# A change to a kernel

A Trainium2 kernel in raw Bass. Each change is traced through the code before it is run; then its result is given, and at the end why.

## The inputs

From the reference program:

~~~python
D_MODEL = 1024
BATCH = 1
SEQ = 1024
DEPTH = 1
DEC_BATCH = 8
DEC_SEQ = 1
PAST_LEN = 1024
PAGE_SIZE = 128
HEAD_DIM = 64
N_HEADS = 8
N_KV_HEADS = 2
GQA_GROUP = N_HEADS // N_KV_HEADS
WINDOW = 128
D_ATTN = N_HEADS * HEAD_DIM
D_KV = N_KV_HEADS * HEAD_DIM
D_LRU = 256
N_LRU_BLOCKS = 4
LRU_BLOCK = D_LRU // N_LRU_BLOCKS
LRU_CONV = 4
LRU_C = 8.0
D_SC = 256
SC_CONV = 3
D_MIX = D_ATTN + D_LRU + D_SC
D_IN = D_ATTN + 2 * D_KV + 2 * D_LRU + 3 * D_SC
D_FF = 2816
FFN_CONV = 3
EPS = 1e-6
kernel_name = "hymba_style_swa_rglru_shortconv_decoder_step"
_drawn_inputs = setup_inputs
def setup_inputs(seed: int = 0) -> dict:
    key = jax.random.key(seed)
    ks = jax.random.split(key, 32)
    nrm = jax.random.normal
    f32 = jnp.float32
    win = min(WINDOW, PAST_LEN)
    u = jax.random.uniform(ks[20], (DEPTH, D_LRU), f32, 0.9, 0.999)
    s = u ** (1.0 / LRU_C)
    lam = jnp.log(s) - jnp.log1p(-s)
    return {
        "x_prompt": nrm(ks[0], (BATCH, SEQ, D_MODEL), f32),
        "x_sample": nrm(ks[1], (DEC_BATCH, DEC_SEQ, D_MODEL), f32),
        "cache_k": nrm(ks[2], (DEPTH, DEC_BATCH, win, N_KV_HEADS, HEAD_DIM), f32),
        "cache_v": nrm(ks[3], (DEPTH, DEC_BATCH, win, N_KV_HEADS, HEAD_DIM), f32),
        "state_rglru": 0.5 * nrm(ks[4], (DEPTH, DEC_BATCH, D_LRU), f32),
        "state_lru_conv": 0.5 * nrm(ks[5], (DEPTH, DEC_BATCH, LRU_CONV - 1, D_LRU), f32),
        "state_sconv": 0.5 * nrm(ks[6], (DEPTH, DEC_BATCH, SC_CONV - 1, D_SC), f32),
        "state_ffn_conv": 0.5 * nrm(ks[7], (DEPTH, DEC_BATCH, FFN_CONV - 1, 2 * D_FF), f32),
        "g_mix": 1.0 + 0.02 * nrm(ks[8], (DEPTH, D_MODEL), f32),
        "w_in": nrm(ks[9], (DEPTH, D_MODEL, D_IN), f32) * D_MODEL ** -0.5,
        "sinks": 0.5 * nrm(ks[10], (DEPTH, N_HEADS), f32),
        "lru_conv_w": nrm(ks[11], (DEPTH, LRU_CONV, D_LRU), f32) * LRU_CONV ** -0.5,
        "lru_conv_b": 0.01 * nrm(ks[12], (DEPTH, D_LRU), f32),
        "lru_wa": nrm(ks[13], (DEPTH, N_LRU_BLOCKS, LRU_BLOCK, LRU_BLOCK), f32) * LRU_BLOCK ** -0.5,
        "lru_ba": 0.01 * nrm(ks[14], (DEPTH, D_LRU), f32),
        "lru_wi": nrm(ks[15], (DEPTH, N_LRU_BLOCKS, LRU_BLOCK, LRU_BLOCK), f32) * LRU_BLOCK ** -0.5,
        "lru_bi": 0.01 * nrm(ks[16], (DEPTH, D_LRU), f32),
        "lru_lambda": lam,
        "sc_conv_w": nrm(ks[17], (DEPTH, SC_CONV, D_SC), f32) * SC_CONV ** -0.5,
        "g_out": 1.0 + 0.02 * nrm(ks[18], (DEPTH, D_MIX), f32),
        "w_out": nrm(ks[19], (DEPTH, D_MIX, D_MODEL), f32) * D_MIX ** -0.5,
        "g_ffn": 1.0 + 0.02 * nrm(ks[21], (DEPTH, D_MODEL), f32),
        "w_up": nrm(ks[22], (DEPTH, D_MODEL, 2 * D_FF), f32) * D_MODEL ** -0.5,
        "ffn_conv_w": nrm(ks[23], (DEPTH, FFN_CONV, 2 * D_FF), f32) * FFN_CONV ** -0.5,
        "w_down": nrm(ks[24], (DEPTH, D_FF, D_MODEL), f32) * D_FF ** -0.5,
        "g_final": 1.0 + 0.02 * nrm(ks[25], (D_MODEL,), f32),
    }
def setup_inputs(seed=0):
    import zlib
    import numpy as np
    out = dict(_drawn_inputs(seed))
    spreads = {}
    factors = {'sinks': 8.0,
     'lru_ba': 8.0,
     'lru_bi': 8.0,
     'g_out': 29.919,
     'g_final': 21.907,
     'g_ffn': 7.19}
    for name, (base, spread) in spreads.items():
        noise = np.random.default_rng([zlib.crc32(name.encode()), seed]).standard_normal(out[name].shape)
        drawn = base * np.exp(spread * noise) if base else spread * noise
        out[name] = __import__('jax').numpy.asarray(drawn.astype(out[name].dtype))
    for name, factor in factors.items():
        out[name] = (out[name] * factor).astype(out[name].dtype)
    return out
~~~

## The kernel

This version passes the check below. Parts that the changes do not touch are left out, as marked.

~~~python
from contextlib import ExitStack
import numpy as np
import concourse.bass as bass
from concourse import mybir
F32 = mybir.dt.float32
F32R = mybir.dt.float32r
ALU = mybir.AluOpType
ACT = mybir.ActivationFunctionType
P = 128
D = 1024
KD = D // P
SEQ = 1024
NS = 8
T = SEQ + NS
NT = 3
TW = T // NT
LAST = TW - NS
HD = 64
G = 2
HG = 4
WIN = 128
# ... lines 22 to 30 left out
Z_SLOTS = 16
OUT_SLOT0 = Z_SLOTS
# ... lines 33 to 38 left out
K_SLOT, LX_SLOTS, LG_SLOTS, V_SLOT, Q_SLOT0, SC_SLOTS, SU_SLOTS, SB_SLOT0 = 0, (1, 3), (2, 4), 5, 6, (10, 12), (11, 13), 14
Z_BLOCK = (0, 6, 7, 8, 9, 1, 2, 3, 4, 5, 10, 11, 13, 14, 12, 15)
FIRST_JOBS = tuple((s, t) for t in range(NT) for s in range(2))
FILL_JOB0 = NT * SC_SLOTS[0]
SB_JOB0 = NT * SB_SLOT0
X_SPLITS = NT * KD
OUT_JOB0 = NT * Z_SLOTS
FFN_JOB0 = OUT_JOB0 + NT * KD
# ... lines 47 to 54 stand in the diff
BLOCK_OF = (0, 2, 1, 3, 4, 5)
END_BLOCK_OF = (0, 1, 4, 5, 2, 3)
DOWN_SLOTS = (1, 3)
# ... lines 58 to 60 left out
def pe_tasks():
    after, order = {}, []
    def put(place, name, reader):
        after.setdefault(place, []).append(name)
        order.append((name, reader))
    for t, j in enumerate((3, 5, 7)):
        put(j, ("norm", "x", t), "A")
    put(20, ("v", 0), "V")
# ... lines 69 to 90 stand in the diff
    if s < 2:
        return FIRST_JOBS.index((s, NT - 1))
    if s < SB_SLOT0:
# ... lines 94 to 96 left out
    if s < FFN_SLOT0:
        return OUT_JOB0 + s - OUT_SLOT0
    if s < FFN_SLOT0 + 2:
        return FFN_JOB0 + 4 + s - FFN_SLOT0
    if s < LOOP_SLOT0:
# ... lines 102 to 107 stand in the diff
        return 2 + s - FFN_SLOT0
    return s % SPLIT
def split_before(s):
    return max((r for r in range(s) if split_of(r) == split_of(s)), default=None)
def z_job(j):
    if j < len(FIRST_JOBS):
        return FIRST_JOBS[j]
# ... lines 115 to 120 stand in the diff
    n = TASK[name]
    return sum(reader == ORDER[n][1] for _, reader in ORDER[: n + 1])
# ... lines 123 to 134 left out
def build(nc, dram, outs):
    ctx = ExitStack()
    with ctx:
# ... lines 138 to 141 left out
        x_sb = sb("x_sb", [P, KD, T])
        h_hi = sb("h_hi", [P, KD, T], F32R)
        h_lo = sb("h_lo", [P, KD, T], F32R)
# ... lines 145 to 151 left out
        zb = sb("zb", [P, 11, T])
        q_sb = zb[:, 0:HG, :]
        k_sb = zb[:, 4, :]
        v_tok = zb[:, 5, 0:SEQ].rearrange("p (n d) -> p n d", n=NB)
        b_out = [zb[:, 6 + c, :] for c in range(2)]
        c_out = [zb[:, 8 + c, :] for c in range(2)]
        rstd = zb[:, 10, :]
# ... lines 159 to 163 left out
        sq_x = [sq] + [zb_flat[:, o:o + KD * TW].rearrange("p (k t) -> p k t", k=KD) for o in (0, 5 * T)]
        sq_b = att[:, 0:2 * T].rearrange("p (c t) -> p c t", c=2)
        sq_a = att[:, 0:HG * TW].rearrange("p (k t) -> p k t", k=HG)
        sq_c = att[:, HG * TW:6 * TW].rearrange("p (k t) -> p k t", k=2)
# ... lines 168 to 175 left out
        gain_mix, gain_out, gain_ffn, gain_fin = (cut(KD) for _ in range(4))
# ... lines 177 to 180 left out
        sc_cw = cut(6).rearrange("p (c k) -> p c k", c=2)
# ... lines 182 to 200 left out
        s_max, s_nmax, s_esink, s_sum = (small[0:32, 40 + 2 * i:42 + 2 * i] for i in range(4))
        h_stage = sb("h_stage", [P, 2, NS + 1])
        lru_stage = sb("lru_stage", [P, 2, 3 + 3 * NS])
        sc_stage = sb("sc_stage", [P, 2, 2 + 2 * NS])
# ... lines 205 to 209 left out
            return flat[:, place[0] - n:place[0]]
        XP = SEQ + 3 + 4 * NS
# ... lines 212 to 218 stand in the diff
        gate_w = scratch(4 * P)
# ... lines 220 to 226 stand in the diff
        ck = c_out[0][:, 0:NS * WIN].rearrange("p (b k) -> p b k", b=NS)
        cv = c_out[1][:, 0:NS * P].rearrange("p (b d) -> p b d", b=NS)
# ... lines 229 to 231 left out
        s_sc = xc[0:32, 100:100 + 2 * (WIN + 1)].rearrange("p (g k) -> p g k", g=G)
# ... lines 233 to 240 left out
        psum = ctx.enter_context(nc.psum_tensor("psum", [P, 8 * 512], F32))
        job_ps = [psum[:, 512 * b:512 * b + TW] for b in range(3)]
# ... lines 243 to 252 left out
        x_back = [sem(f"x_back{m}") for m in range(KD)]
# ... lines 254 to 259 left out
        a_scaled, b_scaled = sem("a_scaled"), sem("b_scaled")
# ... lines 261 to 263 left out
        job_done, job_read = sem("job_done"), sem("job_read")
        task_done, read_a, read_v = sem("task_done"), sem("read_a"), sem("read_v")
# ... lines 266 to 273 left out
        s_ready, s_neg_ready, s_exp_done = sem("s_ready"), sem("s_neg_ready"), sem("s_exp_done")
        xc_ready, decay_ready, bx_ready, root_done, gelu_done = sem("xc_ready"), sem("decay_ready"), sem("bx_ready"), sem("root_done"), sem("gelu_done")
        att_ready, b_ready, c_ready, ab_ready, cm_ready = sem("att_ready"), sem("b_ready"), sem("c_ready"), sem("ab_ready"), sem("cm_ready")
        scratch_free = sem("scratch_free")
# ... lines 278 to 280 left out
        stage_ready, stored, kv_stored = sem("stage_ready"), sem("stored"), sem("kv_stored")
        def tile(t):
            return slice(t * TW, (t + 1) * TW)
# ... lines 284 to 287 left out
        def _(sp):
# ... lines 289 to 304 left out
            for s in range(2, Z_SLOTS):
                load_slot(s, Z_BLOCK[s])
                if s == 4:
                    sp.wait_ge(gate_zeroed, 1)
                    for b in range(4):
                        for w in range(2):
                            o = (b % 2) * HD
                            col = (w * 2 + b // 2) * P + o
                            sp.dma_start(gate_w[o:o + HD, col:col + HD], dram["gate_w"][w, b]).then_inc(gate_landed, 16)
                if s == 6:
                    sp.dma_start(ffn_st[:, :], dram["ffn_state"]).then_inc(state_landed, 16)
                    sp.dma_start(outs["k_old"], dram["k_keep"]).then_inc(stored, 16)
                    sp.dma_start(outs["v_old"], dram["v_keep"]).then_inc(stored, 16)
                if s == 9:
                    sp.wait_ge(job_read, NT * (V_SLOT + 1))
                    sp.dma_start(outs["k_new"], k_sb[:, SEQ - WIN:]).then_inc(kv_stored, 16)
                    sp.dma_start(outs["v_new"], vT[:, SEQ - WIN:]).then_inc(kv_stored, 16)
                if s == 10:
                    sp.wait_ge(b_ready, 2)
                    sp.dma_start(ck, dram["ck"]).then_inc(cache_landed, 16)
                    sp.dma_start(cv, dram["cv"]).then_inc(cache_landed, 16)
            for s in range(OUT_SLOT0, FFN_SLOT0 + RAW):
                if s - RAW >= OUT_SLOT0:
                    sp.wait_ge(w_lo2_ready, s - RAW - OUT_SLOT0 + 1)
# ... lines 329 to 339 stand in the diff
                        sp.dma_start(outs[nm], src[:, :, :]).then_inc(stored, 16)
            for s in range(FFN_SLOT0 + RAW, LOOP_SLOT0):
                load_slot(s, s - OUT_SLOT0)
            with sp.Fori(0, LOOPS) as i:
# ... lines 344 to 349 left out
            sp.wait_ge(act_split, NF + 2)
            sp.dma_start(outs["ffn_tail"], ffn_tail[:, :]).then_inc(stored, 16)
            sp.dma_start(outs["ffn_sample"], ffn_st[:, :]).then_inc(stored, 16)
            for n in range(4 * NT):
                t, m = n // 4, slice(n % 4 * 2, n % 4 * 2 + 2)
                sp.wait_ge(y_ready, n + 1)
# ... lines 356 to 359 left out
        def _(pool):
# ... lines 361 to 371 left out
            def lo(s, width=KD * P):
# ... lines 373 to 392 left out
        def _(act):
            link = Link(act, a_link)
            def hi(s, turn=None):
# ... lines 396 to 415 left out
            def square(src, dst):
                nc.scalar.activation(dst, src, ACT.Square).then_inc(sq_ready, 1)
            def root(name, dst, width):
                act.wait_ge(task_done, done_at(name))
                nc.scalar.activation(dst, (side_ps if name in SIDE else task_ps)[:, 0:TW], ACT.Sqrt, bias=eps[:, 0:1],
                                     scale=1.0 / width).then_inc(read_a, 1)
# ... lines 422 to 441 left out
            root(("norm", "x", 0), rstd[:, tile(0)], D)
            hi(2)
            root(("norm", "x", 1), rstd[:, tile(1)], D)
            hi(3)
            root(("norm", "x", 2), rstd[:, tile(2)], D)
# ... lines 447 to 449 left out
            def sigmoids(c, w):
                for t in range(NT):
                    act.wait_ge(gates_done, 6 * c + 3 * w + t + 1)
                    nc.scalar.activation((r_a, i_g)[w][:, tile(t)], gate_ps[t], ACT.Sigmoid,
                                         bias=(lru_ba, lru_bi)[w][:, c:c + 1]).then_inc(gates_read, 1)
# ... lines 455 to 484 left out
                root(("norm", "B", t), rstd_b[:, tile(t)], 2 * P)
            hi(10)
            def exps(u):
                act.wait_ge(neg_max_ready, u + 1)
                b, low = u % 2, WIN if u < G else 0
                for c in range(HG):
                    nc.scalar.activation(probs[b][:, c, low:], probs[b][:, c, low:], ACT.Exp,
                                         bias=neg_max[b][:, c:c + 1], accum_out=sums[b][:, c:c + 1])
                nc.scalar.activation(sink_exp[b], sink_exp[b], ACT.Exp).then_inc(exp_done, 1)
            def probs_t_copy(u):
                act.wait_ge(trans_done, u + 1)
                if u:
                    act.wait_ge(task_done, done_at(("pv", u - 1)))
# ... lines 498 to 522 stand in the diff
                act.wait_ge(job_done, SB_JOB0 + 2 * t + 2)
                for k in range(6):
# ... lines 525 to 540 stand in the diff
                    ins = nc.scalar.activation(h_hi[:, 6 + k, tile(t)], c_out[k][:, tile(t)], ACT.Copy)
                ins.then_inc(h_hi_ready, 1)
            def x2_hi(t, k0, k1):
                if k0 == 0:
                    act.wait_ge(job_done, OUT_JOB0 + KD * (t + 1))
                    if t:
                        act.wait_ge(task_done, done_at(("norm", "X", t - 1)))
                for k in range(k0, k1):
                    act.wait_ge(job_read, OUT_JOB0 + KD * t + k + 1)
                    nc.scalar.activation(h_hi[:, k, tile(t)], x_sb[:, k, tile(t)], ACT.Copy,
                                         scale=gain_ffn[:, k:k + 1]).then_inc(x2_hi_ready, 1)
                    if k > 2:
# ... lines 553 to 578 stand in the diff
                    root(("norm", "X", 0), rstd[:, tile(0)], D)
            root(("norm", "X", 1), rstd[:, tile(1)], D)
            x2_hi(2, 0, KD)
            hi(FFN_SLOT0 + 2)
            root(("norm", "X", 2), rstd[:, tile(2)], D)
# ... lines 584 to 593 left out
            act.wait_ge(job_done, last_job(FFN_SLOT0) + 1)
# ... lines 595 to 645 left out
        def _(dve):
            V = nc.vector
            link = Link(dve, v_link)
            def sq_tree(which, t, n, sq):
                dve.wait_ge(sq_ready, SQ_STEPS.index((which, t)) + 1)
                while n > 2:
                    n //= 2
                    link(V.tensor_tensor(sq[:, 0:n, :], sq[:, 0:n, :], sq[:, n:2 * n, :], ALU.add))
                V.tensor_tensor(sq[:, 0, :], sq[:, 0, :], sq[:, 1, :], ALU.add).then_inc(sq_sum_ready, 1)
            def reciprocal(name, dst):
                dve.wait_ge(read_a, read_at(name))
                link(V.reciprocal(dst, dst))
# ... lines 658 to 661 left out
            def samples(pad, k):
                return pad[:, SEQ + k - 1:SEQ + k - 1 + k * NS].rearrange("p (b k) -> p b k", b=NS)
# ... lines 664 to 690 left out
            reciprocal(("norm", "x", 0), rstd[:, tile(0)])
# ... lines 692 to 698 left out
                reciprocal(("norm", "x", t), rstd[:, tile(t)])
# ... lines 700 to 727 left out
            def lru_scan(c):
# ... lines 729 to 735 left out
                V.tensor_tensor(b_out[c], b_out[c], g_in[c], ALU.mult).then_inc(b_ready, 1)
            def conv3(pad, w, tmp, out):
                link(V.tensor_scalar(tmp, pad[:, 0:YC], w(0), None, ALU.mult))
                link(V.scalar_tensor_tensor(out=tmp, in0=pad[:, 1:1 + YC], scalar=w(1), in1=tmp,
                                            op0=ALU.mult, op1=ALU.add))
                V.scalar_tensor_tensor(out=out[:, 0:SEQ], in0=pad[:, 2:2 + SEQ], scalar=w(2), in1=tmp[:, 0:SEQ],
                                       op0=ALU.mult, op1=ALU.add)
                return V.scalar_tensor_tensor(out=out[:, SEQ:], in0=samples(pad, 3)[:, :, 2], scalar=w(2),
                                              in1=tmp[:, SEQ + 2:YC:3], op0=ALU.mult, op1=ALU.add)
            pad3 = x_pad[:, 0:PADC]
            def sc_product(c, t):
                dve.wait_ge(job_read, NT * SU_SLOTS[c] + t + 1)
                n = TW if t < NT - 1 else LAST
                dst = pad3[:, 2 + t * TW:2 + t * TW + n]
                ins = V.tensor_tensor(dst, dst, c_out[c][:, t * TW:t * TW + n], ALU.mult)
                if t == NT - 1:
# ... lines 752 to 769 stand in the diff
                if u == 0:
                    dve.wait_ge(consts_made, 5)
# ... lines 772 to 780 left out
                V.tensor_tensor(sink_exp[b].rearrange("p (g c) -> p g c", g=G), sink_pairs[:, half_, :, :],
                                neg_max[b].rearrange("p (g c) -> p g c", g=G), ALU.add).then_inc(neg_max_ready, 1)
            def rescale(u):
                b, low = u % 2, WIN if u < G else 0
                dve.wait_ge(exp_done, u + 1)
                link(V.tensor_tensor(sums[b], sums[b], sink_exp[b], ALU.add))
                link(V.reciprocal(sums[b], sums[b]))
                for c in range(HG):
                    ins = V.tensor_scalar(probs[b][:, c, low:], probs[b][:, c, low:], sums[b][:, c:c + 1], None, ALU.mult)
                ins.then_inc(probs_ready, 1)
            def att_evac(u):
                n, half_ = divmod(u, 2)
                dve.wait_ge(task_done, done_at(("pv", u)))
                V.tensor_copy(q_sb[:, 2 * half_:2 * half_ + 2, n * WIN:(n + 1) * WIN],
                              task_ps[:, 0:2 * WIN].rearrange("p (c q) -> p c q", c=2)).then_inc(read_v, 1)
                dve.wait_ge(read_v, read_at(("pv", u)))
                dve.sem_inc(att_ready, 1)
            def bc(ap):
                return ap.unsqueeze(2).broadcast_to([ap.shape[0], NS, HG])
            def sample_task(k):
# ... lines 801 to 806 left out
                if k == 1:
# ... lines 808 to 815 left out
                    dve.wait_ge(s_exp_done, 1)
# ... lines 817 to 823 left out
                if k == 2:
                    V.tensor_copy(s_pt, task_ps[:, 0:64])
                    V.tensor_copy(s_bc, task_ps[:, 64:96]).then_inc(read_v, 1)
                    dve.wait_ge(read_v, read_at(("sample", 2)))
                    s3 = s_bc.rearrange("p (b c) -> p b c", b=NS)
                    link(V.tensor_tensor(s3, s3, bc(vT[:, SEQ:]), ALU.mult))
                if k == 3:
                    V.tensor_tensor(q_s, task_ps[:, 0:32].rearrange("p (b c) -> p b c", b=NS),
# ... lines 832 to 837 stand in the diff
                        V.memset(x_pad[:, 0:3], 0.0)
                        V.tensor_copy(samples(x_pad, 4)[:, :, 0:3], lru_st[:, 1, :, :])
                    evac(j, x_pad[:, 3:], samples(x_pad, 4)[:, :, 3])
# ... lines 841 to 854 left out
                if j in (20, 21):
                    n = j - 20
                    dve.wait_ge(task_done, done_at(("v", n)))
                    V.tensor_copy(v_tok[:, 4 * n:4 * n + 4, :],
                                  task_ps[:, :].rearrange("p (n d) -> p n d", n=4)).then_inc(read_v, 1)
# ... lines 860 to 873 stand in the diff
                ins.then_inc(a_scaled, 1)
            def fill_evac(n):
                j = FILL_JOB0 + n
                s, t = z_job(j)
                if s in SC_SLOTS:
                    evac(j, c_out[SC_SLOTS.index(s)])
                else:
                    c = SU_SLOTS.index(s)
                    if t == 0:
                        V.memset(pad3[:, 0:2], 0.0)
                        V.tensor_copy(samples(pad3, 3)[:, :, 0:2], sc_st[:, c, :, :])
                    evac(j, pad3[:, 2:], samples(pad3, 3)[:, :, 2])
                    sc_product(c, t)
            def sb_evac(n):
                j = SB_JOB0 + n
# ... lines 889 to 917 stand in the diff
                    ins = V.tensor_tensor(h_lo[:, k, tile(t)], zb[:, (k if k < 4 else k + 2), tile(t)],
                                          f32(h_hi[:, k, tile(t)]), ALU.subtract)
# ... lines 920 to 926 stand in the diff
                                                 op0=ALU.mult, op1=ALU.mult)
                ins.then_inc(cm_ready, 1)
            def c_lo(t):
                dve.wait_ge(cm_ready, t + 1)
                dve.wait_ge(h_hi_ready, X_SPLITS + 2 * t + 2)
                for k in range(2):
                    ins = V.tensor_tensor(h_lo[:, 6 + k, tile(t)], c_out[k][:, tile(t)],
                                          f32(h_hi[:, 6 + k, tile(t)]), ALU.subtract)
                ins.then_inc(h_ready, 1)
            def x2_lo(t, k0, k1):
                for k in range(k0, k1):
# ... lines 938 to 945 left out
                    if k:
                        V.tensor_tensor(x2_sum, x2_sum, x2_sq[k % 2], ALU.add).then_inc(x2_added, 1)
            def w_lo2(s):
                dve.wait_ge(w_hi_ready, s + 1)
                w = slice(KD * P // 2, KD * P)
                V.tensor_tensor(split_lo[split_of(s)][:, w], raw[s % RAW][:, w], f32(split_hi[split_of(s)][:, w]),
                                ALU.subtract).then_inc(w_lo2_ready, 1)
            def out_evac(j):
                t, m = divmod(j, KD)
                dve.wait_ge(job_done, OUT_JOB0 + j + 1)
# ... lines 956 to 991 stand in the diff
                    reciprocal(("norm", "X", 0), rstd[:, tile(0)])
            V.memset(pad_g[:, 0:2], 0.0)
            V.memset(pad_u[:, 0:2], 0.0)
            dve.wait_ge(state_landed, 16)
            def ffn_evac(job, t, pad, i, ps=None):
                dve.wait_ge(job_done, job + 1 if i is None else i * 12 + (job + 1))
                src, scale = job_ps[t] if ps is None else ps, rstd[:, tile(t)]
                if t < NT - 1:
                    V.tensor_tensor(pad[:, 2 + t * TW:2 + (t + 1) * TW], src, scale, ALU.mult).then_inc(job_read, 1)
                else:
                    V.tensor_tensor(pad[:, 2 + t * TW:2 + SEQ], src[:, 0:LAST], scale[:, 0:LAST], ALU.mult)
                    V.tensor_tensor(samples(pad, 3)[:, :, 2], src[:, LAST:], scale[:, LAST:], ALU.mult).then_inc(job_read, 1)
                    dve.wait_ge(job_read, job + 1 if i is None else i * 12 + (job + 1))
# ... lines 1005 to 1030 left out
            reciprocal(("norm", "X", 1), rstd[:, tile(1)])
# ... lines 1032 to 1036 left out
                    reciprocal(("norm", "X", 2), rstd[:, tile(2)])
# ... lines 1038 to 1178 left out
        def _(pe):
            mm = nc.tensor.matmul
            def passes(out, chunks):
                n = 3 * len(chunks)
                at = 0
                for wh, wl, xh, xl in chunks:
                    for a, b in ((wh, xh), (wh, xl), (wl, xh)):
                        ins = mm(out, a, b, start=(at == 0), stop=(at == n - 1))
                        at += 1
                return ins
            def wslot(s, k):
                cols = slice(k * P, (k + 1) * P)
                return split_hi[split_of(s)][:, cols], split_lo[split_of(s)][:, cols]
            def w_lo_wait(s, i):
                pe.wait_ge(w_lo_ready, s + 1 if i is None else i * PER_SLOT + (s + 1))
# ... lines 1194 to 1213 left out
            def gates(c, w):
# ... lines 1215 to 1217 left out
                for t in range(NT):
# ... lines 1219 to 1221 left out
                    else:
                        pe.wait_ge(job_read, NT + t + 1)
                    col = (w * 2 + c) * P
                    mm(gate_ps[t], gate_w[:, col:col + P], xc[:, tile(t)], start=True, stop=True).then_inc(gates_done, 1)
            def fill(i, lo, hi):
                for chunk in range(FILLS * i + lo, FILLS * i + hi):
# ... lines 1228 to 1231 left out
                    if k == 0:
                        w_lo_wait(s, None)
                        pe.wait_ge(job_read, j - 2 if n < 2 else j - 1)
                    wh, wl = wslot(s, k)
                    mm(out, wh, h_hi[:, k, tile(t)], start=(k == 0), stop=False)
                    mm(out, wh, h_lo[:, k, tile(t)], start=False, stop=False)
# ... lines 1238 to 1252 stand in the diff
                if n:
                    before = same[n - 1]
                    pe.wait_ge(read_a if ORDER[TASK[before]][1] == "A" else read_v, read_at(before))
                out_ps = side_ps if name in SIDE else task_ps
                kind = name[0]
                if kind == "norm":
                    _, which, t = name
                    if which == "X":
                        pe.wait_ge(x2_added, (KD - 1) * (t + 1))
# ... lines 1262 to 1269 stand in the diff
                        n = 4 * name[1] + b
                        ins = nc.tensor.transpose(task_ps[:, b * P:(b + 1) * P], vT[:, n * WIN:(n + 1) * WIN], ident[:, :])
                if kind == "pv":
# ... lines 1273 to 1280 left out
                if kind == "sample":
                    sample(name[1]).then_inc(task_done, 1)
                    return
                ins.then_inc(task_done, 1)
            def sample(k):
# ... lines 1286 to 1314 left out
            def scores(u):
                n, half_ = divmod(u, 2)
                low = WIN if n == 0 else 0
                if u:
                    pe.wait_ge(scores_read, u)
                for c in range(2):
                    for g in range(G):
                        rows = slice(g * HD, (g + 1) * HD)
                        ins = mm(score_ps[:, 2 * g + c, low:], q_sb[rows, 2 * half_ + c, n * WIN:(n + 1) * WIN],
                                 k_sb[rows, (n - 1) * WIN + low:(n + 1) * WIN], start=True, stop=True)
                ins.then_inc(scores_done, 1)
            def transposes(u):
                pe.wait_ge(probs_ready, u + 1)
                if u:
                    pe.wait_ge(probs_t_ready, u)
                for s in ([1] if u < G else [0, 1]):
                    for c in range(HG):
                        ins = nc.tensor.transpose(trans_ps[:, s, c * WIN:(c + 1) * WIN],
                                                  probs[u % 2][:, c, s * WIN:(s + 1) * WIN], ident[:, :])
                ins.then_inc(trans_done, 1)
            pe.wait_ge(consts_made, 4)
            for j in range(FILL_JOB0):
                if j < len(FIRST_JOBS):
                    first_job(j, 0, h_ready).then_inc(job_done, 1)
                else:
                    job(j, *z_job(j)).then_inc(job_done, 1)
                if j in (10, 11, 18, 19):
                    gates(j // 16, (10, 11, 18, 19).index(j) % 2)
                if j == 20:
# ... lines 1344 to 1376 stand in the diff
                out = job_ps[J % 3]
                at = 0
# ... lines 1379 to 1384 left out
                        ins = mm(out, a, b, start=(at == 0), stop=(at == 3 * KD - 1))
                        at += 1
# ... lines 1387 to 1392 stand in the diff
            def down_slot(h, s, i=None, base=0, between=None):
                w_lo_wait(s, i)
# ... lines 1395 to 1401 left out
            for f in range(len(FIRST_JOBS)):
                if f < NT:
                    pe.wait_ge(job_read, FFN_JOB0 + f - 2)
                first_job(f, FFN_SLOT0, x2_ready).then_inc(job_done, 1)
# ... lines 1406 to 1453 left out
def kernel(**inputs):
# ... lines 1455 to 1490 left out
    dram = {n[3:]: nc.dram_tensor(n, z.shape, F32, kind="ExternalInput").ap() for n, z in arrays.items()}
# ... lines 1492 to 1513 left out
~~~

## The check

Each version is built for the chip and then run in the instruction-level simulator with its race detector on. The run must end, and the outputs must be finite and agree with the reference within bounds. A version can fail by a data race, a semaphore race, a deadlock, NaN or inf, wrong values, a read of memory that it has not written, or a refusal by the build. The simulator fills memory that was never written with NaN and refuses most reads of bytes that still belong to an earlier tile. The race detector takes semaphore waits and drains, with what follows from them, as order. Queue order serves between TensorE's matmuls and transposes, except in the row-tile case below; on another engine it does not order a compute instruction's write after an earlier compute instruction's read, whatever the distance. It also counts as data races, when nothing orders them, two engines on one PSUM bank and 32-partition quadrant, reads included; two matmuls from different row tiles of one tiling mode into one bank and quadrant; and two Pool instructions in which different Q7 cores both read or both write the same 16 partitions, the cores being counted from each operand's start partition. A wait on an engine's compute instruction covers its earlier compute instructions. Most reads of SBUF or PSUM bytes last written under another tensor's name are refused, padding included.

## Change 1, to the kernel above

~~~diff
--- before.py
+++ after.py
@@ -47,8 +47,9 @@
 LOOP_JOB0 = FFN_JOB0 + 12
 END_JOB0 = LOOP_JOB0 + 12 * LOOPS
 UNITS = NB * G
-FILLS = NT * 4 * KD // UNITS
-FILL_END = {(KD * (n + 1) - 1) // FILLS: n for n in range(NT * 4)}
+FILLS = NT * 6 * KD // UNITS
+FIRST_FILLS = 4
+SPLIT_AT = {0: 11, 2: 12, 5: 13, 8: 14, 9: 15, 12: OUT_SLOT0, 14: OUT_SLOT0 + 1}
 X2_AT = {8: (0, 0, 1), 14: (0, 1, 3), 15: (0, 3, 5), 16: (0, 5, 7), 17: (0, 7, 8), 18: (1, 0, 2), 20: (1, 2, 4), 21: (1, 4, 6),
          22: (1, 6, 7), 23: (1, 7, 8)}
 PER_SLOT = 6
@@ -69,22 +70,27 @@
     put(21, ("v", 1), "V")
     for t in range(NT):
         put(26 + t, ("norm", "B", t), "A")
-    for i in range(UNITS + 2):
+    for i in range(UNITS):
+        if i == 9:
+            put(("early", i), ("norm", "A", 0), "A")
         if i >= 2:
             put(("step", i), ("pv", i - 2), "V")
         if i < 4:
             put(("step", i), ("sample", i), "V")
-        if i == 10:
-            put(("step", i), ("norm", "A", 0), "A")
-    put(SB_JOB0 + 2, ("norm", "C", 0), "A")
-    for o, name in ((2, "A1"), (5, "C1"), (9, "A2"), (11, "C2"), (19, "X0")):
+        if i == 13:
+            put(("step", i), ("norm", "C", 0), "A")
+        if i == 15:
+            put(("step", i), ("norm", "A", 1), "A")
+    for o in range(2):
+        put(OUT_JOB0 + o, ("pv", UNITS - 2 + o), "V")
+    for o, name in ((3, "C1"), (5, "A2"), (6, "C2"), (19, "X0")):
         put(OUT_JOB0 + o, ("norm", name[0], int(name[1])), "A")
     put(FFN_JOB0, ("norm", "X", 1), "A")
     put(FFN_JOB0 + 3, ("norm", "X", 2), "A")
     return after, order
 AFTER, ORDER = pe_tasks()
 TASK = {name: n for n, (name, _) in enumerate(ORDER)}
-SIDE = [name for name, _ in ORDER if name[0] == "sample" or name == ("norm", "A", 0)]
+SIDE = [name for name, _ in ORDER if name[0] == "sample" or name in (("norm", "A", 0), ("norm", "C", 0), ("norm", "A", 1))]
 MAIN = [name for name, _ in ORDER if name not in SIDE]
 SQ_STEPS = (("x", 0), ("x", 1), ("x", 2), ("B", 0), ("A", 0), ("C", 0), ("A", 1), ("C", 1), ("A", 2), ("C", 2))
 def last_job(s):
@@ -102,6 +108,10 @@
         return FFN_JOB0 + NT * (s - FFN_SLOT0 + 1) - 1
     return LOOP_JOB0 + 12 * LOOPS - 1
 def split_of(s):
+    if s in (SB_SLOT0, SB_SLOT0 + 1):
+        return 2 + s - SB_SLOT0
+    if s in (OUT_SLOT0, OUT_SLOT0 + 2):
+        return 1 + s - OUT_SLOT0
     if OUT_SLOT0 <= s < FFN_SLOT0:
         return (2, 0, 1)[(s - OUT_SLOT0) % 3]
     if FFN_SLOT0 <= s < FFN_SLOT0 + 2:
@@ -115,6 +125,8 @@
     if j >= SB_JOB0:
         return SB_SLOT0 + (j - SB_JOB0) % 2, (j - SB_JOB0) // 2
     return divmod(j, NT)
+def fills_in(i):
+    return [n for n in range(NT * 6) if (KD * (n + 1) - 1) // FILLS == i]
 def done_at(name):
     return TASK[name] + 1
 def read_at(name):
@@ -212,7 +224,8 @@
         XC = XP - 3
         x_pad, conv_t, xc, gates, vT, y_c0 = scratch(XP), scratch(XC), scratch(T), scratch(2 * T), scratch(T), scratch(T)
         r_a, i_g = gates[:, 0:T], gates[:, T:2 * T]
-        sq_a0 = gates[:, 0:HG * TW].rearrange("p (k t) -> p k t", k=HG)
+        sq_a01 = gates[:, 0:HG * TW].rearrange("p (k t) -> p k t", k=HG)
+        sq_c0 = gates[:, HG * TW:6 * TW].rearrange("p (k t) -> p k t", k=2)
         rstd_b = r_a
         rstd_a = [k_sb[:, t * TW:(t + 1) * TW] for t in range(NT)]
         rstd_c = [zb[:, 5, t * TW:(t + 1) * TW] for t in range(NT)]
@@ -220,7 +233,7 @@
         mask = scratch(2 * WIN)
         g_in = c_out
         y_c = [y_c0, vT]
-        FREE_EARLY = 5
+        FREE_EARLY = (3, 5)
         PADC = SEQ + 2 + 3 * NS
         YC = PADC - 2
         s_scr = act_f = None
@@ -329,11 +342,14 @@
                 load_slot(s, Z_SLOTS + (s - OUT_SLOT0) % KD if s < FFN_SLOT0 else s - OUT_SLOT0)
                 if s == OUT_SLOT0 + 2:
                     sp.wait_ge(scratch_free, 1)
-                    for m in range(FREE_EARLY):
+                    for m in range(FREE_EARLY[0]):
                         sp.dma_start(x_sb[:, m, :], dram["x"][:, m, :]).then_inc(x_back[m], 16)
                 if s == OUT_SLOT0 + 3:
+                    sp.wait_ge(task_done, done_at(("norm", "A", 1)))
+                    for m in range(*FREE_EARLY):
+                        sp.dma_start(x_sb[:, m, :], dram["x"][:, m, :]).then_inc(x_back[m], 16)
                     sp.wait_ge(job_read, OUT_JOB0)
-                    for m in range(FREE_EARLY, KD):
+                    for m in range(FREE_EARLY[1], KD):
                         sp.dma_start(x_sb[:, m, :], dram["x"][:, m, :]).then_inc(x_back[m], 16)
                     sp.wait_ge(stage_ready, 1)
                     for nm, src in (("h_last", h_stage), ("lru_state", lru_stage), ("sc_state", sc_stage)):
@@ -498,25 +514,6 @@
                 if u >= G:
                     nc.scalar.activation(probs_t[:, 0, :], trans_ps[:, 0, :], ACT.Copy)
                 nc.scalar.activation(probs_t[:, 1, :], trans_ps[:, 1, :], ACT.Copy).then_inc(probs_t_ready, 1)
-            for i in range(UNITS + 2):
-                if i >= 2:
-                    probs_t_copy(i - 2)
-                if i < UNITS:
-                    exps(i)
-                if i == 1:
-                    act.wait_ge(s_neg_ready, 1)
-                    for g in range(G):
-                        nc.scalar.activation(s_sc[:, g, :], s_sc[:, g, :], ACT.Exp, bias=s_nmax[:, g:g + 1],
-                                             accum_out=s_sum[:, g:g + 1])
-                    nc.scalar.activation(s_esink, s_esink, ACT.Exp).then_inc(s_exp_done, 1)
-                if i % 4 == 0:
-                    hi(11 + i // 4)
-                if i == 8:
-                    act.wait_ge(att_ready, 6)
-                    square(q_sb[:, :, tile(0)], sq_a0)
-                if i == UNITS:
-                    act.wait_ge(kv_stored, 16 * 2)
-                    root(("norm", "A", 0), rstd_a[0], HG * P)
             def merged_ab(t):
                 act.wait_ge(b_scaled, 1)
                 act.wait_ge(a_scaled, t + 1)
@@ -525,16 +522,18 @@
                     ins = nc.scalar.activation(h_hi[:, k, tile(t)], zb[:, (k if k < 4 else k + 2), tile(t)], ACT.Copy)
                 ins.then_inc(h_hi_ready, 1)
             def square_a(t):
-                act.wait_ge(att_ready, UNITS)
-                act.wait_ge(kv_stored, 16 * 2)
+                act.wait_ge(att_ready, (6, 12, UNITS)[t])
+                if t:
+                    act.wait_ge(task_done, done_at(("norm", "A", t - 1)))
                 if t > 1:
-                    act.wait_ge(task_done, done_at(("norm", "A", t - 1)))
-                square(q_sb[:, :, tile(t)], sq_a)
+                    act.wait_ge(task_done, done_at(("pv", UNITS - 1)))
+                square(q_sb[:, :, tile(t)], sq_a01 if t < 2 else sq_a)
             def square_c(t):
                 act.wait_ge(job_read, SB_JOB0 + 2 * t + 2)
                 if t:
+                    act.wait_ge(task_done, done_at(("pv", UNITS - 1)))
                     act.wait_ge(task_done, done_at(("norm", "C", t - 1)))
-                square(zb[:, 8:10, tile(t)], sq_c)
+                square(zb[:, 8:10, tile(t)], sq_c if t else sq_c0)
             def merged_c(t):
                 act.wait_ge(cm_ready, t + 1)
                 for k in range(2):
@@ -553,26 +552,52 @@
                         act.wait_ge(x2_added, (KD - 1) * t + k - 2)
                     nc.scalar.activation(x2_sq[k % 2] if k else x2_sum, x_sb[:, k, tile(t)],
                                          ACT.Square).then_inc(x2_sq_ready, 1)
-            merged_ab(0)
-            hi(OUT_SLOT0)
-            square_c(0)
-            root(("norm", "C", 0), rstd_c[0], 2 * P)
-            hi(OUT_SLOT0 + 1)
+            for i in range(UNITS):
+                if i >= 2:
+                    probs_t_copy(i - 2)
+                if i == 8:
+                    square_a(0)
+                if i == 10:
+                    act.wait_ge(kv_stored, 16 * 2)
+                    root(("norm", "A", 0), rstd_a[0], HG * P)
+                if i == 13:
+                    merged_ab(0)
+                    square_c(0)
+                if i == 14:
+                    root(("norm", "C", 0), rstd_c[0], 2 * P)
+                if i == 15:
+                    square_a(1)
+                exps(i)
+                if i == 1:
+                    act.wait_ge(s_neg_ready, 1)
+                    for g in range(G):
+                        nc.scalar.activation(s_sc[:, g, :], s_sc[:, g, :], ACT.Exp, bias=s_nmax[:, g:g + 1],
+                                             accum_out=s_sum[:, g:g + 1])
+                    nc.scalar.activation(s_esink, s_esink, ACT.Exp).then_inc(s_exp_done, 1)
+                if i in SPLIT_AT:
+                    hi(SPLIT_AT[i])
+            probs_t_copy(UNITS - 2)
             merged_c(0)
+            root(("norm", "A", 1), rstd_a[1], HG * P)
+            probs_t_copy(UNITS - 1)
             for o in range(NT * KD):
                 hi(OUT_SLOT0 + o + 2)
-                if o in (0, 6):
-                    square_a(1 + o // 6)
-                if o in (1, 7):
-                    square_c(1 + o // 6)
-                if o in (3, 10):
-                    root(("norm", "A", 1 + o // 10), rstd_a[1 + o // 10], HG * P)
-                if o in (5, 11):
-                    root(("norm", "C", 1 + o // 11), rstd_c[1 + o // 11], 2 * P)
-                if o in (5, 12):
-                    merged_ab(1 + o // 12)
-                if o in (6, 13):
-                    merged_c(1 + o // 13)
+                if o == 1:
+                    merged_ab(1)
+                if o in (2, 4):
+                    square_c(o // 2)
+                if o == 3:
+                    square_a(2)
+                    root(("norm", "C", 1), rstd_c[1], 2 * P)
+                if o == 4:
+                    merged_c(1)
+                if o == 6:
+                    root(("norm", "A", 2), rstd_a[2], HG * P)
+                    root(("norm", "C", 2), rstd_c[2], 2 * P)
+                if o == 9:
+                    merged_ab(2)
+                if o == 10:
+                    merged_c(2)
                 if o in X2_AT:
                     x2_hi(*X2_AT[o])
                 if o == 19:
@@ -752,18 +777,27 @@
                     link(ins)
                     s = samples(pad3, 3)[:, :, 2]
                     link(V.tensor_tensor(s, s, c_out[c][:, SEQ:], ALU.mult))
-            def sc_conv(c):
-                V.tensor_copy(sc_stage[:, c, 0:2], pad3[:, SEQ:SEQ + 2])
-                stage = V.tensor_copy(sc_stage[:, c, 2:].rearrange("p (b k) -> p b k", b=NS), samples(pad3, 3)[:, :, 1:3])
-                if c:
-                    stage.then_inc(stage_ready, 1)
-                    dve.wait_ge(kv_stored, 16 * 2)
-                link(conv3(pad3, lambda k: sc_cw[:, c, k:k + 1], conv_t[:, 0:YC], y_c[c]))
-                ins = V.tensor_tensor(y_c[c], y_c[c], rstd, ALU.mult)
-                link(ins)
-                if c:
-                    dve.wait_ge(task_done, done_at(("norm", "A", 0)))
-                    dve.sem_inc(scratch_free, 1)
+            def sc_conv(c, part):
+                tmp, out, w = conv_t[:, 0:YC], y_c[c], lambda k: sc_cw[:, c, k:k + 1]
+                if part == 0:
+                    V.tensor_copy(sc_stage[:, c, 0:2], pad3[:, SEQ:SEQ + 2])
+                    stage = V.tensor_copy(sc_stage[:, c, 2:].rearrange("p (b k) -> p b k", b=NS), samples(pad3, 3)[:, :, 1:3])
+                    if c:
+                        stage.then_inc(stage_ready, 1)
+                    link(V.tensor_scalar(tmp, pad3[:, 0:YC], w(0), None, ALU.mult))
+                    link(V.scalar_tensor_tensor(out=tmp, in0=pad3[:, 1:1 + YC], scalar=w(1), in1=tmp,
+                                                op0=ALU.mult, op1=ALU.add))
+                if part == 1:
+                    if c:
+                        dve.wait_ge(kv_stored, 16 * 2)
+                    V.scalar_tensor_tensor(out=out[:, 0:SEQ], in0=pad3[:, 2:2 + SEQ], scalar=w(2), in1=tmp[:, 0:SEQ],
+                                           op0=ALU.mult, op1=ALU.add)
+                    link(V.scalar_tensor_tensor(out=out[:, SEQ:], in0=samples(pad3, 3)[:, :, 2], scalar=w(2),
+                                                in1=tmp[:, SEQ + 2:YC:3], op0=ALU.mult, op1=ALU.add))
+                if part == 2:
+                    link(V.tensor_tensor(out, out, rstd, ALU.mult))
+                    if c:
+                        dve.sem_inc(scratch_free, 1)
             def score_max(u):
                 b, half_, low = u % 2, u % 2, WIN if u < G else 0
                 dve.wait_ge(scores_done, u + 1)
@@ -832,6 +866,8 @@
                                     s_bc.rearrange("p (b c) -> p b c", b=NS), ALU.add).then_inc(read_v, 1)
             for j in range(len(FIRST_JOBS), FILL_JOB0):
                 s, t = z_job(j)
+                if 27 <= j < 30:
+                    reciprocal(("norm", "B", j - 27), rstd_b[:, tile(j - 27)])
                 if s in LX_SLOTS:
                     if t == 0:
                         dve.wait_ge(xc_ready, 1)
@@ -860,14 +896,12 @@
                 if j == 25:
                     dve.wait_ge(sq_ready, SQ_STEPS.index(("B", 0)) + 1)
                     V.tensor_tensor(sq_b[:, 0, :], sq_b[:, 0, :], sq_b[:, 1, :], ALU.add).then_inc(sq_sum_ready, 1)
-                if 27 <= j < 30:
-                    reciprocal(("norm", "B", j - 27), rstd_b[:, tile(j - 27)])
-            for c in range(2):
-                ins = V.scalar_tensor_tensor(out=b_out[c], in0=b_out[c], scalar=gain_out[:, 4 + c:5 + c], in1=rstd_b,
-                                             op0=ALU.mult, op1=ALU.mult)
-            ins.then_inc(b_scaled, 1)
+            def b_scale():
+                for c in range(2):
+                    ins = V.scalar_tensor_tensor(out=b_out[c], in0=b_out[c], scalar=gain_out[:, 4 + c:5 + c], in1=rstd_b,
+                                                 op0=ALU.mult, op1=ALU.mult)
+                ins.then_inc(b_scaled, 1)
             def a_scale(t):
-                reciprocal(("norm", "A", t), rstd_a[t])
                 for k in range(HG):
                     ins = V.scalar_tensor_tensor(out=q_sb[:, k, tile(t)], in0=q_sb[:, k, tile(t)], scalar=gain_out[:, k:k + 1],
                                                  in1=rstd_a[t], op0=ALU.mult, op1=ALU.mult)
@@ -889,29 +923,10 @@
                 s, t = z_job(j)
                 c = s - SB_SLOT0
                 dve.wait_ge(job_done, j + 1)
-                V.tensor_tensor(c_out[c][:, tile(t)], job_ps[j % 3], y_c[c][:, tile(t)], ALU.mult).then_inc(job_read, 1)
+                V.tensor_tensor(c_out[c][:, tile(t)], job_ps[(j - FILL_JOB0) % 2], y_c[c][:, tile(t)], ALU.mult).then_inc(job_read, 1)
             dve.wait_ge(job_read, FILL_JOB0)
             V.tensor_tensor(s_qk.rearrange("p (b c) -> p b c", b=NS), q_sb[:, :, SEQ:].rearrange("p c b -> p b c"),
                             bc(k_sb[:, SEQ:]), ALU.mult).then_inc(s_ready, 1)
-            for i in range(UNITS + 2):
-                if 1 <= i <= UNITS:
-                    rescale(i - 1)
-                if i < UNITS:
-                    score_max(i)
-                if i == 8:
-                    sc_conv(0)
-                if i == UNITS:
-                    sc_conv(1)
-                if i >= 2:
-                    att_evac(i - 2)
-                if i < 4:
-                    sample_task(i)
-                if i in FILL_END:
-                    fill_evac(FILL_END[i])
-                if i == 9:
-                    sq_tree("A", 0, HG, sq_a0)
-                if i >= UNITS:
-                    sb_evac(i - UNITS)
             def ab_lo(t, k0, k1):
                 dve.wait_ge(h_hi_ready, X_SPLITS + 2 * t + 1)
                 for k in range(k0, k1):
@@ -920,7 +935,6 @@
                 if k1 == 6:
                     ins.then_inc(h_ready, 1)
             def c_scale(t):
-                reciprocal(("norm", "C", t), rstd_c[t])
                 for c in range(2):
                     ins = V.scalar_tensor_tensor(out=c_out[c][:, tile(t)], in0=c_out[c][:, tile(t)],
                                                  scalar=gain_out[:, 6 + c:7 + c], in1=rstd_c[t],
@@ -956,36 +970,77 @@
                 dve.wait_ge(x_back[m], 16)
                 V.tensor_tensor(x_sb[:, m, tile(t)], job_ps[(OUT_JOB0 + j) % 3], x_sb[:, m, tile(t)],
                                 ALU.add).then_inc(job_read, 1)
-            a_scale(0)
-            sq_tree("C", 0, 2, sq_c)
-            sb_evac(2)
-            w_lo2(OUT_SLOT0)
-            ab_lo(0, 0, 6)
-            sb_evac(3)
-            c_scale(0)
+            for i in range(UNITS):
+                if i:
+                    rescale(i - 1)
+                score_max(i)
+                if i == 2:
+                    b_scale()
+                if i in (6, 7, 8):
+                    sc_conv(0, i - 6)
+                if i == 8:
+                    sq_tree("A", 0, HG, sq_a01)
+                if i == 10:
+                    reciprocal(("norm", "A", 0), rstd_a[0])
+                    a_scale(0)
+                if i == 11:
+                    sc_conv(1, 0)
+                if i == 12:
+                    sc_conv(1, 1)
+                    sc_conv(1, 2)
+                if i == 13:
+                    sq_tree("C", 0, 2, sq_c0)
+                    ab_lo(0, 0, 6)
+                if i == 14:
+                    reciprocal(("norm", "C", 0), rstd_c[0])
+                    w_lo2(OUT_SLOT0)
+                if i == 15:
+                    c_scale(0)
+                    sq_tree("A", 1, HG, sq_a01)
+                if i < 4:
+                    sample_task(i)
+                for n in fills_in(i):
+                    (fill_evac if n < NT * 4 else sb_evac)(n if n < NT * 4 else n - NT * 4)
+                if i >= 2:
+                    att_evac(i - 2)
+            rescale(UNITS - 1)
             w_lo2(OUT_SLOT0 + 1)
-            sb_evac(4)
             c_lo(0)
-            sb_evac(5)
             for o in range(NT * KD):
                 if o + 2 < NT * KD:
                     w_lo2(OUT_SLOT0 + o + 2)
                 else:
                     dve.wait_ge(w_lo_ready, FFN_SLOT0)
                     w_lo_ffn(OUT_SLOT0 + o + 2)
+                if o == 0:
+                    reciprocal(("norm", "A", 1), rstd_a[1])
                 out_evac(o)
-                if o in (1, 8):
-                    sq_tree("A", 1 + o // 8, HG, sq_a)
-                if o in (3, 10):
-                    a_scale(1 + o // 10)
-                    sq_tree("C", 1 + o // 10, 2, sq_c)
-                if o in (5, 12):
-                    c_scale(1 + o // 12)
-                if o in (6, 7, 13, 14):
-                    t, k0 = 1 + o // 13, 3 * (o in (7, 14))
-                    ab_lo(t, k0, k0 + 3)
-                    if k0:
-                        c_lo(t)
+                if o < 2:
+                    att_evac(UNITS - 2 + o)
+                if o == 0:
+                    a_scale(1)
+                if o in (2, 4):
+                    sq_tree("C", o // 2, 2, sq_c)
+                if o in (2, 3):
+                    ab_lo(1, 3 * (o - 2), 3 * (o - 1))
+                if o == 3:
+                    sq_tree("A", 2, HG, sq_a)
+                if o == 4:
+                    reciprocal(("norm", "C", 1), rstd_c[1])
+                    c_scale(1)
+                if o == 5:
+                    c_lo(1)
+                if o == 7:
+                    reciprocal(("norm", "A", 2), rstd_a[2])
+                if o == 8:
+                    a_scale(2)
+                    reciprocal(("norm", "C", 2), rstd_c[2])
+                if o == 9:
+                    c_scale(2)
+                if o in (10, 11):
+                    ab_lo(2, 3 * (o - 10), 3 * (o - 9))
+                if o == 12:
+                    c_lo(2)
                 if o in X2_AT:
                     x2_lo(*X2_AT[o])
                 if o == 20:
@@ -1238,15 +1293,6 @@
                     ins = mm(out, wl, h_hi[:, k, tile(t)], start=False, stop=(k == KD - 1))
                     if k == KD - 1:
                         ins.then_inc(job_done, 1)
-            def sb_job(n):
-                j = SB_JOB0 + n
-                s, t = z_job(j)
-                w_lo_wait(s, None)
-                pe.wait_ge(job_read, j - 1 if n < 2 else j - 2)
-                if n == 2:
-                    pe.wait_ge(read_a, read_at(("norm", "A", 0)))
-                passes(job_ps[j % 3], [(*wslot(s, k), h_hi[:, k, tile(t)], h_lo[:, k, tile(t)])
-                                       for k in range(KD)]).then_inc(job_done, 1)
             def task(name):
                 same = SIDE if name in SIDE else MAIN
                 n = same.index(name)
@@ -1262,8 +1308,8 @@
                         total = x2_sum
                     else:
                         pe.wait_ge(sq_sum_ready, SQ_STEPS.index((which, 0 if which == "B" else t)) + 1)
-                        total = {"x": sq_x[t][:, 0, :], "B": sq_b[:, 0, tile(t)], "A": (sq_a if t else sq_a0)[:, 0, :],
-                                 "C": sq_c[:, 0, :]}[which]
+                        total = {"x": sq_x[t][:, 0, :], "B": sq_b[:, 0, tile(t)], "A": (sq_a if t > 1 else sq_a01)[:, 0, :],
+                                 "C": (sq_c if t else sq_c0)[:, 0, :]}[which]
                     ins = mm(out_ps[:, 0:TW], ones[:, :], total, start=True, stop=True)
                 if kind == "v":
                     for b in range(4):
@@ -1344,33 +1390,31 @@
                     pe.wait_ge(job_read, NT * (V_SLOT + 1))
                 for name in AFTER.get(j, []):
                     task(name)
-            for i in range(UNITS + 2):
-                if i < UNITS:
-                    if i == 0:
-                        fill(i, 0, FILLS // 2)
-                        pe.wait_ge(job_read, FILL_JOB0)
-                    scores(i)
-                    if i:
-                        fill(i, 0, FILLS // 2)
-                else:
-                    sb_job(i - UNITS)
+            for i in range(UNITS):
+                if i == 0:
+                    fill(i, 0, FIRST_FILLS)
+                    pe.wait_ge(job_read, FILL_JOB0)
+                scores(i)
+                early = AFTER.get(("early", i), [])
+                lo = FIRST_FILLS if i == 0 or early else 0
+                if early:
+                    fill(i, 0, lo)
+                    for name in early:
+                        task(name)
+                fill(i, lo, FILLS)
                 for name in AFTER.get(("step", i), []):
                     task(name)
-                if i < UNITS:
-                    fill(i, FILLS // 2, FILLS)
-                if 1 <= i <= UNITS:
+                if i:
                     transposes(i - 1)
-            for n in range(2, 6):
-                sb_job(n)
-                for name in AFTER.get(SB_JOB0 + n, []):
-                    task(name)
             for j in range(NT * KD):
                 t, m = divmod(j, KD)
                 s = OUT_SLOT0 + j
                 J = OUT_JOB0 + j
                 pe.wait_ge(w_lo_ready, s + 1)
                 pe.wait_ge(w_lo2_ready, j + 1)
-                pe.wait_ge(job_read, J - 2)
+                pe.wait_ge(job_read, J - 1 if j < 2 else J - 2)
+                if j == 2:
+                    pe.wait_ge(read_a, read_at(("norm", "A", 1)))
                 if m == 0:
                     pe.wait_ge(h_ready, X_SPLITS + 2 * t + 1)
                 xs = lambda k: (h_hi[:, k, tile(t)], h_lo[:, k, tile(t)])
@@ -1387,6 +1431,8 @@
                 ins.then_inc(job_done, 1)
                 for name in AFTER.get(J, []):
                     task(name)
+                if j == 0:
+                    transposes(UNITS - 1)
             def up_slot(j, s, i=None):
                 for t in range(NT):
                     job(j + t, s, t, i).then_inc(job_done, 1)
~~~

### Trace

Step 1. Hunks in order.
- Constants: `FILLS` goes from 6 to 9; `FILL_END` is replaced by `fills_in`; `FIRST_FILLS` and `SPLIT_AT` are new.
- `pe_tasks`: attention steps shrink to 16, norm A0 moves to ("early", 9), C0 to step 13, A1 to step 15, and pv14/pv15 to the first two output jobs. `SIDE` gains C0 and A1.
- `split_of`: slots 14, 15, 16, 18 go to buffers 2, 3, 1, 3.
- Scratch: `sq_a01` and `sq_c0` lie in `gates`; `FREE_EARLY` is a pair.
- SP: the reload of x is cut into three parts.
- ACT: the attention loop moves below its helpers, with new places for squares, roots and merges.
- DVE: `sc_conv` has parts; reciprocals leave `a_scale`/`c_scale`; `b_scale` runs at i == 2; `sb_evac` reads `job_ps[(j - FILL_JOB0) % 2]`; the attention loop is reordered.
- PE: `sb_job` is gone, the fills cover the SB jobs, and the output jobs wait differently.

Step 2. Fill counts. 3*6*8/16 = 9 chunks per step, 144 in all. Job n ends in step (8(n+1)-1)//9: n=0 in 0, n=1 in 1, n=8 in 7, n=11 in 10, n=16 and n=17 in 15. All 18 jobs are covered once. `z_job(42)` gives slot 14, t=0, and `z_job(47)` gives slot 15, t=2, so every SB tile is visited.

Step 3. PSUM reuse at the output. Job 48 takes bank 0, last used by n=16 (job 46); `J - 1` = 47 means job 46 was read. Job 49 takes bank 1, after job 47; it waits for 48. Job 50 takes bank 2 and also waits for A1's read. These waits suffice if the fills alternate banks 0 and 1; the line that sets `out` in `fill` is left out, but `sb_evac` agrees with that.

Step 4. Are the squares' scratch bytes free? `gates` has 2064 columns; `sq_a01` takes 0:1376 and `sq_c0` 1376:2064, which fits. `rstd_b` is `gates[:, 0:1032]` and `b_scale` reads it at i == 2. `square_a(0)` waits for `att_ready` 6, incremented by DVE after that, so the overwrite is ordered. `square_a(1)` waits for A0's task, the last reader of the old sums.

Step 5. Are keys and values dead when rstd tiles land on them? `rstd_a[0]` is `k_sb` 0:344, last read by scores(7). Its root waits for a task after scores(9). `rstd_a[1]` is 344:688, last read by scores(13), and its task is in step 15. `rstd_c[0]` covers value blocks 0 to 2, last read by pv(7), while C0 follows pv(11). `square_a(1)` needs q through column 687, so n up to 5 and unit 11; 12 is the right count.

Step 6. Does the ACT read order match `ORDER`? A readers in the list that the change moves: A0, C0, A1, C1, A2, C2. ACT issues their roots at i = 10, i = 14, after the loop, o = 3, and o = 6 twice. They agree.

Step 7. Does the DVE read order match `ORDER`? The V readers are listed by `pe_tasks`: v0, v1, then step 0 gives sample0, step 1 sample1, step 2 `("pv", 0)` and then `("sample", 2)`, because the pv `put` stands before the sample `put`. `read_at` returns the number of same-reader entries up to and including the name. So `read_at(("sample", 2))` = 6: v0, v1, sample0, sample1, pv0, sample2.

The old DVE loop had `att_evac(i - 2)` before `sample_task(i)`. The new one has `if i < 4: sample_task(i)`, then the fills, then `if i >= 2: att_evac(i - 2)`. Trip by trip:
- before the loop: v0 and v1, `read_v` = 2;
- i = 0: sample0, 3;
- i = 1: sample1, 4;
- i = 2: `sample_task(2)` first. It does `V.tensor_copy(s_bc, task_ps[:, 64:96]).then_inc(read_v, 1)`, giving 5, then `dve.wait_ge(read_v, read_at(("sample", 2)))`, a wait for 6.

Step 8. Can anything else supply the sixth increment? PE does not increment `read_v`, and ACT's readers use `read_a`. The pv0 increment is in `att_evac(0)`, issued by DVE later in the same trip, behind the blocked wait. Samples 0 and 1 have their increments in left-out lines. The passing order could not end with fewer than 6 at that wait. Could it have had a surplus? Then the waits that protect task banks would pass one read early, and nothing printed shows a second increment. Counting one per V task, DVE stops for good. Queues execute in order, so PE then stalls on `probs_ready`, ACT on `neg_max_ready`, and the outputs are never finished.

Step 9. Is there an earlier hazard? `ck` is `c_out[0][:, 0:1024]`, and `fill_evac(0)` now writes `c_out[0]` tile 0 at i = 0, behind sample_task(0) only. Formerly it followed sample_task(1). If PE's `sample(1)` still reads `ck`, that is an unordered overwrite before i = 2. The body of `sample` is left out, so this stays open. `cv` lies in `c_out[1]`, first written by slot 12 at i = 6, after sample 3.

Step 10. Remaining places. The buffers behind `split_hi[2]` and `[3]` are allocated in left-out lines; no verdict is drawn from them. The x reload for chunks 3 and 4 waits for A1's task, the last reader of `sq_a01`. The later chunks wait for `job_read` 48, after the last read of `y_c`.

Step 11. Weighing. The self-wait in trip 2 is independent of schedule: the sum reaches 5 where 6 is demanded, and the missing unit comes from the same engine further down. The possible overwrite of `ck` would come earlier but depends on unseen lines. The forecast is a hang on the Vector engine at `sample_task(2)`.

Verdict before the run: it deadlocks (chance of passing: 4 in 100).

### Result

The version deadlocked.

~~~text
DeadlockException: Deadlock detected!
simulate(): machine quiescent with 51 timeline(s) still parked — deadlock:
  core 0 I-119: parked on SemWait { wait: SyncWait { sync_type: semaphore, id: 131, ant_name: Some("w_hi_ready"), wait_mode: sem_ge_imm, wait_value: Some(14), wait_reg: None }, receive_overhead_ns: 0 }
  core 0 I-1527: parked on SemWait { wait: SyncWait { sync_type: semaphore, id: 140, ant_name: Some("read_v"), wait_mode: sem_ge_imm, wait_value: Some(6), wait_reg: None }, receive_overhead_ns: 7 }
  core 0 I-4010: parked on SemWait { wait: SyncWait { sync_type: semaphore, id: 137, ant_name: Some("job_read"), wait_mode: sem_ge_imm, wait_value: Some(33), wait_reg: None }, receive_overhead_ns: 29 }
  core 0 I-419: parked on SemWait { wait: SyncWait { sync_type: semaphore, id: 131, ant_name: Some("
~~~

## Trying a fix

Steps 7 and 8 found it: I-1527 is parked on `read_v` for 6, the self-wait of `sample_task(2)`. `w_hi_ready` 14 and `job_read` 33 belong to other parked instructions; the message is cut. Moving `att_evac` first restores the order that `ORDER` still keeps.

~~~diff
--- before.py
+++ after.py
@@ -998,10 +998,10 @@
                     c_scale(0)
                     sq_tree("A", 1, HG, sq_a01)
+                if i >= 2:
+                    att_evac(i - 2)
                 if i < 4:
                     sample_task(i)
                 for n in fills_in(i):
                     (fill_evac if n < NT * 4 else sb_evac)(n if n < NT * 4 else n - NT * 4)
-                if i >= 2:
-                    att_evac(i - 2)
             rescale(UNITS - 1)
             w_lo2(OUT_SLOT0 + 1)
~~~

With pv0 evacuated first, `read_v` is 5 and then 6 at the self-wait; pv1 and sample3 give 7 and 8. PE issues the pv task before the sample, and a fill job never needs an evacuation from its own step, so no cycle follows. The early write of `c_out[0]` over `ck`, the unseen split buffers and the later output order could still hide a second fault. Chance of passing: 77 in 100.

The patched version passed the check.

The run confirms that the order of `att_evac` and `sample_task` was the fault and that no second one that the check finds lay behind it; the patched version was not run on a chip. The patch cures the fault and adds no wait. It reaches further than the fault does: for steps 4 to 15, which have no `sample_task`, it also moves `att_evac(i - 2)` ahead of the fill evacuations. That gives up the change's placement there.

## Why change 1 failed

The deciding rule comes from the code: `read_at` counts the entries of the same reader in `ORDER` up to the name, so the increments that a self-wait counts have to stand ahead of it on the same engine. Before change 1, `att_evac(i - 2)` stood ahead of `sample_task(i)`. The Trainium skill's PSUM page calls the VectorE queue strict FIFO, and its page on debugging hangs names unsatisfiable semaphore waits as a cause, so a chip would likely hang too.

The trace in hindsight. Step 7 decided it, with step 8 closing off other increments. Step 8 has one false point: "PE then stalls on `probs_ready`". `rescale(1)` has been issued before the block, so `transposes(1)` has its count of 2. PE goes on to the fill of job 34 (n = 4, begun in step 3), which waits for `j - 1` = 33 while 30 + 2 jobs are read. The message shows a parked wait with that count. Step 8 also leaned on left-out increments of samples 0 and 1; the parked wait agrees with its count of 5. Step 9 left open the earlier write of `c_out[0]` over `ck`: the patched version still has `fill_evac(0)` at i = 0 and passes, so it is no fault for the check. Step 3 relied on the left-out line that sets the fill's bank, and step 10 drew no verdict on the left-out buffer lines; the pass shows no fault in either.

To carry over. When evacuations are reordered on an engine whose waits use positions in a task list such as `ORDER`, replay that engine's issue order against the list for each trip, and check that every counted increment which that same engine makes stands ahead of the wait.
